# A change to a kernel

A Trainium2 kernel in Tile for eight cores. Each change is traced through the code before it is run; then its result is given, and at the end why.

## The inputs

From the reference program:

~~~python
D_MODEL = 1024
BATCH = 1
SEQ = 1024
DEPTH = 2
GRID_W = 64
CTX_LEN = 256
HEAD_DIM = 64
BLOCK = 128
WINDOW = 128
ATTN_SCALE = HEAD_DIM ** -0.5
ROPE_THETA = 10000.0
AXIS_FREQS = HEAD_DIM // 4
A_HEADS = 4
A_KV_HEADS = 2
B_HEADS = 4
B_KV_HEADS = 2
C_HEADS = 8
C_HEAD_DIM = 64
C_INNER = C_HEADS * C_HEAD_DIM
C_GROUPS = 2
C_STATE = 128
C_CONV = 5
C_CHUNK = 128
C_CONV_CH = C_INNER + 2 * C_GROUPS * C_STATE
MIX_WIDTH = (A_HEADS + B_HEADS) * HEAD_DIM + C_INNER
PROJ_SIZES = (A_HEADS * HEAD_DIM, A_KV_HEADS * HEAD_DIM, A_KV_HEADS * HEAD_DIM,
              B_HEADS * HEAD_DIM, B_KV_HEADS * HEAD_DIM, B_KV_HEADS * HEAD_DIM,
              C_INNER, C_CONV_CH, 2 * C_HEADS)
IN_COLS = sum(PROJ_SIZES)
D_FF = -(-8 * D_MODEL // (3 * 256)) * 256
DEEPNORM_ALPHA = (2 * DEPTH) ** 0.25
DEEPNORM_BETA = (8 * DEPTH) ** -0.25
LN_EPS = 1e-5
RMS_EPS = 1e-6
F32 = jnp.float32
kernel_name = 'hybrid_hymba_dit_prefix_block'
_drawn_inputs = setup_float32
def setup_float32(seed: int = 0) -> dict:
    key = jax.random.key(0)
    ks = jax.random.split(key, 23)
    nrm = lambda k, shape, scale: jax.random.normal(k, shape, F32) * scale
    dt0 = jnp.exp(jax.random.uniform(ks[13], (DEPTH, 2, C_HEADS), F32, math.log(1e-3), math.log(1e-1)))
    return {
        'x': nrm(ks[0], (BATCH, SEQ, D_MODEL), 1.0),
        'c': nrm(ks[1], (BATCH, D_MODEL), 1.0),
        'ctx': nrm(ks[2], (BATCH, CTX_LEN, D_MODEL), 1.0),
        'c_ctx': nrm(ks[3], (D_MODEL,), 1.0),
        'w_ada': nrm(ks[4], (DEPTH, D_MODEL, 6 * D_MODEL), 0.5 * D_MODEL ** -0.5),
        'b_ada': nrm(ks[5], (DEPTH, 6 * D_MODEL), 0.01),
        'w_in': nrm(ks[6], (DEPTH, D_MODEL, IN_COLS), D_MODEL ** -0.5),
        'sink': nrm(ks[7], (DEPTH, A_HEADS), 0.5),
        'q_gain': 1.0 + nrm(ks[8], (DEPTH, HEAD_DIM), 0.02),
        'k_gain': 1.0 + nrm(ks[9], (DEPTH, HEAD_DIM), 0.02),
        'conv_w': nrm(ks[10], (DEPTH, C_CONV, C_CONV_CH), C_CONV ** -0.5),
        'conv_b': nrm(ks[11], (DEPTH, C_CONV_CH), 0.01),
        'a_log': jnp.log(jax.random.uniform(ks[12], (DEPTH, 2, C_HEADS), F32, 1.0, 16.0)),
        'dt_bias': dt0 + jnp.log(-jnp.expm1(-dt0)),
        'd_skip': 1.0 + nrm(ks[14], (DEPTH, C_HEADS), 0.02),
        'gnorm_w': 1.0 + nrm(ks[15], (DEPTH, C_INNER), 0.02),
        'w_out': nrm(ks[16], (DEPTH, MIX_WIDTH, D_MODEL), DEEPNORM_BETA * MIX_WIDTH ** -0.5),
        'ln1_g': 1.0 + nrm(ks[17], (DEPTH, D_MODEL), 0.02),
        'ln1_b': nrm(ks[18], (DEPTH, D_MODEL), 0.01),
        'ln2_g': 1.0 + nrm(ks[19], (DEPTH, D_MODEL), 0.02),
        'ln2_b': nrm(ks[20], (DEPTH, D_MODEL), 0.01),
        'w_gu': nrm(ks[21], (DEPTH, D_MODEL, 2 * D_FF), D_MODEL ** -0.5),
        'w_down': nrm(ks[22], (DEPTH, D_FF, D_MODEL), DEEPNORM_BETA * D_FF ** -0.5),
    }
def setup_float32(seed=0):
    import zlib
    import numpy as np
    out = dict(_drawn_inputs(seed))
    spreads = {}
    factors = {'ctx': 8.0,
     'c_ctx': 4.588,
     'b_ada': 8.0,
     'sink': 64.0,
     'q_gain': 8.0,
     'k_gain': 8.0,
     'conv_b': 8.0,
     'd_skip': 35.859,
     'gnorm_w': 30.076,
     'ln1_b': 4.07,
     'ln2_b': 4.028}
    for name, (base, spread) in spreads.items():
        noise = np.random.default_rng([zlib.crc32(name.encode()), seed]).standard_normal(out[name].shape)
        drawn = base * np.exp(spread * noise) if base else spread * noise
        out[name] = __import__('jax').numpy.asarray(drawn.astype(out[name].dtype))
    for name, factor in factors.items():
        out[name] = (out[name] * factor).astype(out[name].dtype)
    return out
def setup_inputs():
    return {k: jnp.asarray(v).astype(jnp.bfloat16) for k, v in setup_float32(0).items()}
~~~

## The kernel

This version passes the check below. Parts that the changes do not touch are left out, as marked.

~~~python
import numpy as np
import ml_dtypes
import concourse.bass as bass
import concourse.tile as tile
from concourse import mybir
BF = mybir.dt.bfloat16
F32 = mybir.dt.float32
F16 = mybir.dt.float16
ACT = mybir.ActivationFunctionType
OP = mybir.AluOpType
AX = mybir.AxisListType
ALL = ("core_a", "core_b", "hbm")
GROUPS = [list(range(8))]
D = 1024
KT = 8
NX = 128
NC = 32
NT = NX + NC
FF = 2816
NFF = FF // 128
ALPHA = 4.0 ** 0.25
NEG = -30000.0
PAY = 644
SEND = 264
XW = 168
CW = 164
C0 = 132
def input_shard_spec():
    return {
        "x": (None, ALL, None),
        "ctx": (None, ALL, None),
        "c": (None, ALL),
        "c_ctx": (ALL,),
        "w_ada": (None, ALL, None),
    }
# ... lines 36 to 75 left out
def kernel(tc, ins, outs):
# ... lines 77 to 81 left out
    t_f16 = nc.inline_tensor(f16np, name="cst_f16")
    t_bf = nc.inline_tensor(bfnp, name="cst_bf")
    t_core = nc.inline_tensor(corenp, name="cst_core")
    t_edge = nc.inline_tensor(edgenp, name="cst_edge")
    pid = nc.partition_id()
    with ExitStack() as st:
        cp = st.enter_context(tc.sbuf_pool(name="const", bufs=1))
# ... lines 89 to 92 left out
        def bank(name, shape, dt=F32):
            return pp.tile(shape, dt, name=name, tag="a")
        def bank2(name, shape, dt=F32):
            return pq.tile(shape, dt, name=name, tag="s")
        SHARE = {"PT1": "ffT", "bk2": "ax", "hs2": "snd", "hs4": "snd",
                 "lnsq": "mixT", "lnxn": "uT", "xjk": "jk", "cjk": "jk", "xn_in": "xgf", "cn_in": "cgf",
                 "cdd0": "cdd", "cdd1": "cdd", "cto0": "cxde0", "cto1": "cxde1", "xto0": "xxde0", "xto1": "xxde1",
                 "qksq": "xgn", "lnm2": "qkrs", "m1": "lnvar", "fo0": "xgm0", "fo1": "xgm1", "rT": "xp"}
        def S(name, shape, dt=F16, bufs=None):
            tag = SHARE.get(name, name)
            if bufs is None:
                return sp.tile(shape, dt, name=name, tag=tag)
            return sp.tile(shape, dt, name=name, tag=tag, bufs=bufs)
        V, SC, PE, GP, SP = nc.vector, nc.scalar, nc.tensor, nc.gpsimd, nc.sync
        phase = {"pre": None, "ops": []}
        NOSYNC = mybir.DependencyInfo(mybir.DependencyClass.NoSync, mybir.DependencyReason.DATA)
        def act_phase(which):
            p = SC.preload_act_table(ACT.Silu) if which == "silu" else \
                SC.preload_act_table_set("natural_log_exp_and_others")
            for o in phase["ops"]:
                tc.add_manual_dep(p.ins, o.ins.name, NOSYNC, reason="phase")
            phase["pre"], phase["ops"] = p, []
        def TA(*a, **k):
            o = SC.activation(*a, **k)
            if phase["pre"] is not None:
                tc.add_manual_dep(o.ins, phase["pre"].ins.name, NOSYNC, reason="phase")
            phase["ops"].append(o)
            return o
        craw = cp.tile([128, 2], BF, name="craw")
        SC.dma_start(out=craw[:, 0:1], in_=ins["c"].rearrange("o k -> k o"))
        SC.dma_start(out=craw[:, 1:2], in_=ins["c_ctx"].rearrange("(k o) -> k o", o=1))
# ... lines 124 to 126 left out
        def wtile(name):
            return wp.tile([128, 4096], BF, name=name, tag="w")
        ada0 = wtile("ada0")
        SP.dma_start(out=ada0[:, 0:2048], in_=ins["w_ada"][0, :, 0:2048])
        cbf = cp.tile([128, 384], BF, name="cbf")
        SP.dma_start(out=cbf[:], in_=t_bf[:, :])
        stc = cp.tile([96, 128], BF, name="stc")
        SP.dma_start(out=stc[:], in_=ins["b_ada"].rearrange("l (j p) -> (l j) p", p=128))
        SP.dma_start(out=xin[:], in_=ins["x"][0])
        SP.dma_start(out=cin[:], in_=ins["ctx"][0])
        cf = cp.tile([128, 1024], F16, name="cf")
        ccore = cp.tile([128, 768], F16, name="ccore")
        cedge = cp.tile([128, 2], F32, name="cedge")
        IDB, BLK, MEANB = cbf[:, 0:128], cbf[:, 128:256], cbf[:, 256:384]
        ID, GT, LT, LE, GE, ONES, MEAN, PERM = (cf[:, k * 128:(k + 1) * 128] for k in range(8))
        COS, SIN, MLQ, MRQ, MLT, MRT = (ccore[:, k * 128:(k + 1) * 128] for k in range(6))
        sta = cp.tile([96, 128], BF, name="sta")
        stb = cp.tile([96, 128], BF, name="stb")
        bcr = cp.tile([128, 88], BF, name="bcr")
        def load_conv_params():
            for i, nm in enumerate(("conv_b", "ln1_g", "ln1_b", "ln2_g", "ln2_b", "gnorm_w")):
                n = 8 if nm == "gnorm_w" else 16
                SP.dma_start(out=sta[16 * i:16 * i + n, :], in_=ins[nm].rearrange("l (j p) -> (l j) p", p=128))
            SP.dma_start(out=stb[0:80, :], in_=ins["conv_w"].rearrange("l k (j p) -> (l k j) p", p=128))
            for i, nm in enumerate(("q_gain", "k_gain")):
                for hh in range(2):
                    SP.dma_start(out=stb[80 + 2 * i:82 + 2 * i, hh * 64:hh * 64 + 64], in_=ins[nm][:, :])
        def load_bcast():
            SP.dma_start(out=bcr[:, 0:8], in_=ins["sink"].rearrange("l h -> (l h)").partition_broadcast(128))
            SP.dma_start(out=bcr[:, 8:24], in_=ins["d_skip"].rearrange("l h -> (l h)").partition_broadcast(128))
            SP.dma_start(out=bcr[:, 24:56], in_=ins["a_log"].rearrange("l d h -> (l d h)").partition_broadcast(128))
            SP.dma_start(out=bcr[:, 56:88], in_=ins["dt_bias"].rearrange("l d h -> (l d h)").partition_broadcast(128))
        def load_in(l):
            w = ins["w_in"][l].rearrange("(o p) c -> p o c", p=128)
            def ld(name, parts):
                t = wtile(name)
                v = t[:].rearrange("p (o c) -> p o c", o=KT)
                for (dst, src, n) in parts:
                    SP.dma_start(out=v[:, :, dst:dst + n], in_=w[:, :, src:src + n])
                return v
            dtw = cp.tile([128, KT, 16], BF, name=f"dtw{l}")
            x0 = ld(f"win_x0_{l}", [(0, 1536, 512)])
            if l == 0:
                SP.dma_start(out=cf[:], in_=t_f16[:, :])
            x1 = ld(f"win_x1_{l}", [(0, 2048, 512)])
            if l == 0:
                load_conv_params()
            SP.dma_start(out=dtw[:], in_=w[:, :, 2560:2576])
            kv = ld(f"win_kv_{l}", [(0, 256, 256), (256, 768, 256)])
            if l == 0:
                SP.dma_start(out=ccore[:], in_=t_core[bass.ds(pid, 1), :, :].rearrange("o p f -> (o p) f"))
                SP.dma_start(out=cedge[:], in_=t_edge[bass.ds(pid, 1), :, :].rearrange("o p f -> (o p) f"))
                load_bcast()
            z = ld(f"win_z_{l}", [(0, 1024, 512)])
            qn = ld(f"win_q_{l}", [(0, 0, 256), (256, 512, 256)])
            return (x0, x1, kv, z, qn), dtw
        def load_out(l):
            w = ins["w_out"][l].rearrange("(o p) c -> p o c", p=128)
            r = []
            for i in range(2):
                t = wtile(f"wout{l}_{i}")
                SP.dma_start(out=t[:].rearrange("p (o c) -> p o c", o=4), in_=w[:, 4 * i:4 * i + 4, :])
                r.append(t[:].rearrange("p (o c) -> p o c", o=4))
            return r
        def load_gu(l, i):
            w = ins["w_gu"][l].rearrange("(o p) c -> p o c", p=128)
            t = wtile(f"wgu{l}_{i}")
            v = t[:].rearrange("p (o g c) -> p o g c", o=KT, g=2)
            for g in range(2):
                SP.dma_start(out=v[:, :, g, :], in_=w[:, :, g * FF + i * 256:g * FF + (i + 1) * 256])
            return v
        def load_dn(l, i):
            w = ins["w_down"][l].rearrange("(o p) c -> p o c", p=128)
            t = wtile(f"wdn{l}_{i}")
            n = min(4, NFF - 4 * i)
            v = t[:].rearrange("p (o c) -> p o c", o=4)
            SP.dma_start(out=v[:, 0:n, :], in_=w[:, 4 * i:4 * i + n, :])
            return v
        w_in0 = load_in(0)
        eps_ln = cp.tile([128, 1], F32, name="eps_ln")
        V.memset(eps_ln[:], 1e-5)
        eps_rms = cp.tile([128, 1], F32, name="eps_rms")
        V.memset(eps_rms[:], 1e-6)
        one_c = cp.tile([128, 1], F32, name="one_c")
        V.memset(one_c[:], 1.0)
        csl = cp.tile([128, 2], F16, name="csl")
        TA(csl[:], craw[:], ACT.Silu)
        modv = [cp.tile([128, 48, 2], F32, name=f"modv{l}") for l in range(2)]
        def ada_matmuls(ps, wt, wcol, j0, n):
            for j in range(n):
                PE.matmul(ps[:, (j0 + j) * 2:(j0 + j) * 2 + 2], wt[:, wcol + j * 128:wcol + (j + 1) * 128], csl[:],
                          start=True, stop=True)
        def gather(dst, src, name):
            with tc.collective(replica_groups=GROUPS, shared_outs=[dst[:]], sems=1) as cc:
                (recv,) = cc.sems
                inc = cc.remote_dma_broadcast_einops(dst[:], src, remote_sem=recv, repeat="R p f -> S p R f")
                cc.wait_inc(recv, inc, acquire=[dst[:]])
        def alltoall(dst, src, name):
            with tc.collective(replica_groups=GROUPS, shared_outs=[dst[:]], sems=1) as cc:
                (recv,) = cc.sems
                inc = cc.remote_dma_broadcast_einops(dst[:], src, remote_sem=recv, rearrange="R P S F -> S P R F")
                cc.wait_inc(recv, inc, acquire=[dst[:]])
        psm = bank("psm", [128, 96])
        ada_matmuls(psm, ada0, 0, 0, 16)
        m0 = cp.tile([128, 32], F32, name="m0")
        V.tensor_copy(m0[:], psm[:, 0:32])
        mg0 = cp.tile([128, 8, 32], F32, name="mg0")
        gather(mg0, m0[:], "mod0")
        pcols = cp.tile([128, 272], F32, name="pcols")
# ... lines 236 to 247 left out
        def PC(nm, l, i=0, n=1):
            base = {"cb": l * 8, "g1": 16 + l * 8, "b1": 32 + l * 8, "g2": 48 + l * 8, "b2": 64 + l * 8, "gn": 80 + l * 4,
                    "cw": 88 + l * 40, "qg": 168 + l, "kg": 170 + l, "ba": 172 + l * 48}[nm]
            return pcols[:, base + i:base + i + n]
        def finish_mod(l, j0, j1, gathered):
            n = j1 - j0
            sl = modv[l][:, j0:j1, :]
            V.tensor_reduce(sl.rearrange("p j w -> p (j w)"), gathered.rearrange("p r f -> p f r"), axis=AX.X, op=OP.add)
            V.tensor_tensor(sl, sl, PC("ba", l, j0, n).unsqueeze(2).to_broadcast([128, n, 2]), OP.add)
        finish_mod(0, 0, 16, mg0[:])
# ... lines 258 to 263 left out
        ppa = bank("ppa", [128, 176], BF)
        PE.transpose(ppa[:, 0:88], sta[0:88, :], IDB[0:88, 0:88])
        PE.transpose(ppa[:, 88:172], stb[0:84, :], IDB[0:84, 0:84])
        V.tensor_copy(pcols[:, 0:172], ppa[:, 0:172])
        bcf = cp.tile([128, 88], F32, name="bcf")
        V.tensor_copy(bcf[:], bcr[:])
        aneg_ = cp.tile([128, 32], F32, name="aneg")
        sinkf = [bcf[:, l * 4:l * 4 + 4] for l in range(2)]
        dskip = [bcf[:, 8 + l * 8:16 + l * 8] for l in range(2)]
        aneg = [aneg_[:, l * 16:l * 16 + 16] for l in range(2)]
        dtb = [bcf[:, 56 + l * 16:72 + l * 16] for l in range(2)]
        sinkc = cp.tile([128, 1], F32, name="sinkc")
        for h in range(4):
            V.tensor_copy(sinkc[32 * h:32 * h + 32, :], sinkf[0][32 * h:32 * h + 32, h:h + 1])
        pay = cp.tile([128, PAY], F16, name="pay")
        GP.memset(pay[:], 1.0)
        cvn = cp.tile([128, 2, 4, 65], F16, name="cvn")
        GP.memset(cvn[:], 1.0)
        upx = [cp.tile([128, 4, 128], F16, name=f"upx{b}") for b in range(2)]
        upc = [cp.tile([128, 4, NC], F16, name=f"upc{b}") for b in range(2)]
        aoc2 = [cp.tile([128, 2, 64], F16, name=f"aoc{b}") for b in range(2)]
        for b in range(2):
            GP.memset(upx[b][:], 0.0)
            GP.memset(upc[b][:], 0.0)
            GP.memset(aoc2[b][:], 0.0)
        def layer_norm_T(rT, nt, og, ob, xout, hout, modl):
            sq = S("lnsq", [128, KT, NT], BF)
            stp = bank("lnst", [128, 2, nt])
# ... lines 292 to 331 left out
        def fold_mod(name, l_ln, og, ob, l_mod, jsc, jsh):
            g = cp.tile([128, KT, 2], F32, name=name + "g")
            b = cp.tile([128, KT, 2], F32, name=name + "b")
            sc = modv[l_mod][:, jsc:jsc + 8, :]
            V.tensor_tensor(g[:], sc, PC(og, l_ln, 0, 8).unsqueeze(2).to_broadcast([128, KT, 2]), OP.mult)
            V.tensor_tensor(b[:], sc, PC(ob, l_ln, 0, 8).unsqueeze(2).to_broadcast([128, KT, 2]), OP.mult)
            V.tensor_tensor(b[:], b[:], modv[l_mod][:, jsh:jsh + 8, :], OP.add)
            return g, b
        def make_dg(l):
            dg = S("dg", [128, 5, KT, 128], BF)
            for k in range(KT):
                for tp in range(5):
                    V.tensor_scalar(dg[:, tp, k, :], IDB, PC("cw", l, tp * 8 + k), None, OP.mult)
            return dg
# ... lines 346 to 348 left out
        dg = make_dg(0)
        for l in range(2):
            last = l == 1
            nq = NX if last else NT
            (wx0, wx1, wkv, wz, wqn), wdt = w_in0 if l == 0 else load_in(l)
            if l == 0:
                ada1 = wtile("ada1")
                SP.dma_start(out=ada1[:], in_=ins["w_ada"][0, :, 2048:6144])
                ada2 = wtile("ada2")
                SP.dma_start(out=ada2[:], in_=ins["w_ada"][1, :, 0:4096])
                ada3 = wtile("ada3")
                SP.dma_start(out=ada3[:, 0:2048], in_=ins["w_ada"][1, :, 4096:6144])
            wo = load_out(l)
# ... lines 362 to 380 left out
            psv = bank("psv", [128, 272])
# ... lines 382 to 436 left out
            wq = wtile(f"wqp{l}")[:].rearrange("p (o c) -> p o c", o=KT)
# ... lines 438 to 490 left out
                def bcast(ap):
                    return ap.unsqueeze(2).to_broadcast([P, 8, 64])
# ... lines 493 to 508 left out
            def rms_rs(sq, nn, shape, tag):
                pms = bank("pms", shape)
                PE.matmul(pms[:], BLK, sq, start=True, stop=True)
                rs = S(tag, shape, F32)
                TA(rs[:], pms[:], ACT.Ln, bias=eps_rms[:])
                TA(rs[:], rs[:], ACT.Exp, scale=-0.5)
                return rs
# ... lines 516 to 527 left out
            qrs = rms_rs(qsq[:, :, 0:nq], nq, [128, 2, nq], "qkrs")
# ... lines 529 to 531 left out
            for br in range(2):
# ... lines 533 to 538 left out
                for g in range(2):
                    pr = slice(64 * g, 64 * g + 64)
                    V.tensor_tensor(upx[br][pr, 2 * g:2 * g + 2, :], qt1[pr], qt2[pr], OP.add)
                    if not last:
                        GP.tensor_copy(upc[br][pr, 2 * g:2 * g + 2, :], uq[pr, br, :, NX:NT])
            nk = 2 if last else 4
            bk = S(f"bk{nk}", [128, 8, nk * 64], BF)
            cst = bk if nk == 4 else S("bk4", [128, 8, 256], BF)
            seqs = [[("c", i) for i in range(8)] + [("x", i) for i in range(8)],
                    [("c", 7 - i) for i in range(8)] + [("x", 7 - i) for i in range(8)]]
            def slot(s, dr):
                kind, i = s
                if kind == "c":
                    return cst[:, i, (2 + dr) * 64:(3 + dr) * 64]
                return bk[:, i, dr * 64:(dr + 1) * 64]
            for dr in range(2):
                GP.memset(slot(seqs[dr][0], dr), 0.0)
            for s_ in range(15):
                for dr in range(2):
                    a, b = seqs[dr][s_], seqs[dr][s_ + 1]
                    kf = (2 if a[0] == "c" else 0) + dr
                    V.scalar_tensor_tensor(slot(b, dr), slot(a, dr), rvf[:, a[1], 128 + kf:129 + kf],
                                           rv[:, a[1], kf * 64:(kf + 1) * 64], OP.mult, OP.add)
            hs = S(f"hs{nk}", [128, 8, nk * 64], BF)
            alltoall(hs, bk[:], f"hs{l}")
            def ssd_diag(P, c0, r, tagp):
                dtaf = r["dtaf"]
                psg = bank("psg", [P, 2, P])
                for g in range(2):
                    PE.matmul(psg[:, g, :], uT[:, 4 + g, c0:c0 + P], uT[:, 6 + g, c0:c0 + P], start=True, stop=True)
                Ms, xds = [], []
                for dr, msk, lhs in ((0, LE, GT), (1, GE, LT)):
                    xd = S(tagp + f"xd{dr}", [P, 8, 64], F16)
                    GP.tensor_tensor(xd[:], r["xs3"], r["dt"][:, dr * 8:dr * 8 + 8].unsqueeze(2).to_broadcast([P, 8, 64]),
                                     OP.mult)
                    xds.append(xd)
                    gm = S(tagp + f"gm{dr}", [P, 2, P], BF)
                    V.tensor_tensor(gm[:], psg[:], msk[0:P, 0:P].unsqueeze(1).to_broadcast([P, 2, P]), OP.mult)
                    dd = S(tagp + f"dd{dr}", [P, 8, P], F16)
                    for h in range(8):
                        GP.tensor_scalar(dd[:, h, :], msk[0:P, 0:P], dtaf[:, dr * 8 + h:dr * 8 + h + 1], None, OP.mult)
                    E = S(tagp + f"E{dr}", [P, 8, P], BF)
                    step = 4 if P == 128 else 8
                    for h0 in range(0, 8, step):
                        ps = bank("pseg", [P, step, P])
                        PE.matmul(ps[:], lhs[0:P, 0:P], dd[:, h0:h0 + step, :], start=True, stop=True)
                        TA(E[:, h0:h0 + step, :], ps[:], ACT.Exp)
                    for g in range(2):
                        V.tensor_tensor(E[:, 4 * g:4 * g + 4, :], E[:, 4 * g:4 * g + 4, :],
                                        gm[:, g, :].unsqueeze(1).to_broadcast([P, 4, P]), OP.mult)
                    Ms.append(E)
                t3 = S(tagp + "t3", [P, 8, 64], BF)
                GP.tensor_tensor(t3[:], r["xs3"], dskip[l][0:P, :].unsqueeze(2).to_broadcast([P, 8, 64]), OP.mult)
                r["Ms"], r["t3"], r["xd"] = Ms, t3, xds
            def ssd_out(P, c0, r, hs, kf, tagp, szt, mixT, m0):
                ee = r["ee"]
                ts = [r["t3"]]
                for dr in range(2):
                    po = bank("poff", [P, 8, 64])
                    for g in range(2):
                        PE.matmul(po[:, 4 * g:4 * g + 4, :], uT[:, 6 + g, c0:c0 + P],
                                  hs[:, 4 * g:4 * g + 4, (kf + dr) * 64:(kf + dr) * 64 + 64], start=True, stop=True)
                    t = S(tagp + f"to{dr}", [P, 8, 64], BF)
                    V.tensor_tensor(t[:], po[:], ee[:, 16 + dr * 8:24 + dr * 8].unsqueeze(2).to_broadcast([P, 8, 64]), OP.mult)
                    ts.append(t)
                py = bank("py", [P, 8, 64])
                PE.matmul(py[:], ID[0:P, 0:P], ts[0][:], start=True, stop=False)
                for h in range(8):
                    for dr in range(2):
                        PE.matmul(py[:, h, :], r["Ms"][dr][:, h, :], r["xd"][dr][:, h, :], start=False, stop=False)
                PE.matmul(py[:], ID[0:P, 0:P], ts[1][:], start=False, stop=False)
                PE.matmul(py[:], ID[0:P, 0:P], ts[2][:], start=False, stop=True)
                g_ = S(tagp + "gf", [P, 512], F32)
                V.tensor_tensor(g_[:], py[:].rearrange("p h d -> p (h d)"), szt[:], OP.mult)
                ms = S(tagp + "ms", [P, 2], F32)
                jk = S(tagp + "jk", [P, 512], BF)
                for g in range(2):
                    SC.activation(jk[:, g * 256:g * 256 + 256], g_[:, g * 256:g * 256 + 256], ACT.Square,
                                  accum_out=ms[:, g:g + 1])
                TA(ms[:], ms[:], ACT.Ln, scale=1.0 / 256.0, bias=eps_rms[0:P, :])
                TA(ms[:], ms[:], ACT.Exp, scale=-0.5)
                gn = S(tagp + "gn", [P, 512], F16)
                for g in range(2):
                    V.tensor_scalar(gn[:, g * 256:g * 256 + 256], g_[:, g * 256:g * 256 + 256], ms[:, g:g + 1], None, OP.mult)
                pt = bank("ptg", [128, 4, P], F16)
                for i in range(4):
                    PE.transpose(pt[:, i, :], gn[:, i * 128:(i + 1) * 128], ID[0:P, 0:P])
                for i in range(4):
                    if i % 2:
                        SC.mul(mixT[:, 4 + i, m0:m0 + P], pt[:, i, :], PC("gn", l, i))
                    else:
                        V.tensor_scalar(mixT[:, 4 + i, m0:m0 + P], pt[:, i, :], PC("gn", l, i), None, OP.mult)
            mixT = S("mixT", [128, KT, NT], F16)
# ... lines 632 to 644 left out
            for br in range(2):
                nxt = 3 if br == 0 else 8
                def kx(t):
                    if br == 0:
                        return own[:, 0:128] if t == 1 else kw[:, 0 if t == 0 else 1, 0:128]
                    return kvg[:, t, 258:386]
                def vx(g, t):
                    if br == 0:
                        if t == 1:
                            return own[:, 128 + 65 * g:193 + 65 * g]
                        return kw[:, 0 if t == 0 else 1, 128 + 65 * g:193 + 65 * g]
                    return kvg[:, t, 386 + 65 * g:451 + 65 * g]
# ... lines 657 to 688 left out
                PT = S(f"PT{br}", [128, nxt + 2, 4, 128], F16)
# ... lines 690 to 757 left out
            ssd_diag(128, 0, rx, "x")
            if not last:
                ssd_diag(NC, C0, rc, "c")
# ... lines 761 to 763 left out
            if l == 0:
                psm1 = bank("psm", [128, 96])
                ada_matmuls(psm1, ada1, 0, 0, 32)
                psm2 = bank("psm", [128, 96])
                ada_matmuls(psm2, ada2, 0, 0, 32)
                ada_matmuls(psm2, ada3, 0, 32, 16)
                m1 = cp.tile([128, 160], F32, name="m1")
                V.tensor_copy(m1[:, 0:64], psm1[:, 0:64])
                V.tensor_copy(m1[:, 64:160], psm2[:])
                mg1 = wtile("mg1")[:, 0:2560].bitcast(F32).rearrange("p (r f) -> p r f", r=8)
# ... lines 774 to 781 left out
                foldA["in1"] = fold_mod("in1", 0, "g2", "b2", 1, 8, 0)
            def residual(rT, ps, mts, gate_j, xres, nt):
                for i, mt in enumerate(mts):
                    V.scalar_tensor_tensor(rT[:, mt, 0:NX], ps[:, i, 0:NX], modv[l][:, gate_j + mt, 0:1],
                                           xres[:, mt, 0:NX], OP.mult, OP.add)
                    if nt > NX:
                        V.scalar_tensor_tensor(rT[:, mt, NX:NT], ps[:, i, NX:NT], modv[l][:, gate_j + mt, 1:2],
                                               xres[:, mt, NX:NT], OP.mult, OP.add)
# ... lines 790 to 804 left out
            for i in range(11):
                wg = load_gu(l, i)
# ... lines 807 to 820 left out
            wd = [load_dn(l, i) for i in range(6)]
# ... lines 822 to 830 left out
            if not last:
                xT = S("xres", [128, KT, NT], F16, bufs=2)
# ... lines 833 to 848 left out
~~~

## The check

Each version is built for the chip and then run in the instruction-level simulator with its race detector on. The run must end, and the outputs must be finite and agree with the reference within bounds. A version can fail by a data race, a semaphore race, a deadlock, NaN or inf, wrong values, a read of memory that it has not written, or a refusal by the build. The simulator fills memory that was never written with NaN and refuses most reads of bytes that still belong to an earlier tile. Tile gives a tile its slot at its first write; tiles of one tag take their slots in the order in which the code first writes them, while other ready work may be reordered; a deadlock over slots is found when the kernel is built.

## Change 1, to the kernel above

~~~diff
--- before.py
+++ after.py
@@ -97,7 +97,7 @@
         SHARE = {"PT1": "ffT", "bk2": "ax", "hs2": "snd", "hs4": "snd",
                  "lnsq": "mixT", "lnxn": "uT", "xjk": "jk", "cjk": "jk", "xn_in": "xgf", "cn_in": "cgf",
                  "cdd0": "cdd", "cdd1": "cdd", "cto0": "cxde0", "cto1": "cxde1", "xto0": "xxde0", "xto1": "xxde1",
-                 "qksq": "xgn", "lnm2": "qkrs", "m1": "lnvar", "fo0": "xgm0", "fo1": "xgm1", "rT": "xp"}
+                 "qksq": "xgn", "lnm2": "qkrs", "wqp": "ffT", "mg1": "PT0", "m1": "lnvar", "fo0": "xgm0", "fo1": "xgm1", "rT": "xp"}
         def S(name, shape, dt=F16, bufs=None):
             tag = SHARE.get(name, name)
             if bufs is None:
@@ -142,67 +142,89 @@
         COS, SIN, MLQ, MRQ, MLT, MRT = (ccore[:, k * 128:(k + 1) * 128] for k in range(6))
         sta = cp.tile([96, 128], BF, name="sta")
         stb = cp.tile([96, 128], BF, name="stb")
+        stg4 = cp.tile([4, 128], BF, name="stg4")
         bcr = cp.tile([128, 88], BF, name="bcr")
-        def load_conv_params():
-            for i, nm in enumerate(("conv_b", "ln1_g", "ln1_b", "ln2_g", "ln2_b", "gnorm_w")):
-                n = 8 if nm == "gnorm_w" else 16
-                SP.dma_start(out=sta[16 * i:16 * i + n, :], in_=ins[nm].rearrange("l (j p) -> (l j) p", p=128))
-            SP.dma_start(out=stb[0:80, :], in_=ins["conv_w"].rearrange("l k (j p) -> (l k j) p", p=128))
+        for i, nm in enumerate(("conv_b", "ln1_g", "ln1_b", "ln2_g", "ln2_b", "gnorm_w")):
+            n = 8 if nm == "gnorm_w" else 16
+            SC.dma_start(out=sta[16 * i:16 * i + n, :], in_=ins[nm].rearrange("l (j p) -> (l j) p", p=128))
+        SC.dma_start(out=stb[0:80, :], in_=ins["conv_w"].rearrange("l k (j p) -> (l k j) p", p=128))
+        SYNC = mybir.DependencyInfo(mybir.DependencyClass.Sync, mybir.DependencyReason.DATA)
+        chain = {"prev": None, "gate": None}
+        def LD(out_, in_):
+            d = SP.dma_start(out=out_, in_=in_)
+            if chain["prev"] is not None:
+                tc.add_manual_dep(d.ins, chain["prev"].ins.name, NOSYNC, reason="stream")
+            if chain["gate"] is not None:
+                tc.add_manual_dep(d.ins, chain["gate"].ins.name, SYNC, reason="gate")
+                chain["gate"] = None
+            chain["prev"] = d
+        W = {}
+        def l_win(l, nm, parts):
+            def f():
+                w = ins["w_in"][l].rearrange("(o p) c -> p o c", p=128)
+                v = wtile(f"win_{nm}_{l}")[:].rearrange("p (o c) -> p o c", o=KT)
+                for (dst, src, n) in parts:
+                    LD(v[:, :, dst:dst + n], w[:, :, src:src + n])
+                W[nm, l] = v
+            return f
+        def l_dt(l):
+            def f():
+                t = cp.tile([128, KT, 16], BF, name=f"dtw{l}")
+                LD(t[:], ins["w_in"][l].rearrange("(o p) c -> p o c", p=128)[:, :, 2560:2576])
+                W["dt", l] = t
+            return f
+        def l_ada(nm, l, c0, n):
+            def f():
+                t = wtile(nm)
+                LD(t[:, 0:n], ins["w_ada"][l, :, c0:c0 + n])
+                W[nm] = t
+            return f
+        def l_out(l, i):
+            def f():
+                w = ins["w_out"][l].rearrange("(o p) c -> p o c", p=128)
+                v = wtile(f"wout{l}_{i}")[:].rearrange("p (o c) -> p o c", o=4)
+                LD(v, w[:, 4 * i:4 * i + 4, :])
+                W["out", l, i] = v
+            return f
+        def l_gu(l, i):
+            def f():
+                w = ins["w_gu"][l].rearrange("(o p) c -> p o c", p=128)
+                v = wtile(f"wgu{l}_{i}")[:].rearrange("p (o g c) -> p o g c", o=KT, g=2)
+                for g in range(2):
+                    LD(v[:, :, g, :], w[:, :, g * FF + i * 256:g * FF + (i + 1) * 256])
+                W["gu", l, i] = v
+            return f
+        def l_dn(l, i):
+            def f():
+                w = ins["w_down"][l].rearrange("(o p) c -> p o c", p=128)
+                n = min(4, NFF - 4 * i)
+                v = wtile(f"wdn{l}_{i}")[:].rearrange("p (o c) -> p o c", o=4)
+                LD(v[:, 0:n, :], w[:, 4 * i:4 * i + n, :])
+                W["dn", l, i] = v
+            return f
+        def l_gains():
             for i, nm in enumerate(("q_gain", "k_gain")):
                 for hh in range(2):
-                    SP.dma_start(out=stb[80 + 2 * i:82 + 2 * i, hh * 64:hh * 64 + 64], in_=ins[nm][:, :])
-        def load_bcast():
-            SP.dma_start(out=bcr[:, 0:8], in_=ins["sink"].rearrange("l h -> (l h)").partition_broadcast(128))
-            SP.dma_start(out=bcr[:, 8:24], in_=ins["d_skip"].rearrange("l h -> (l h)").partition_broadcast(128))
-            SP.dma_start(out=bcr[:, 24:56], in_=ins["a_log"].rearrange("l d h -> (l d h)").partition_broadcast(128))
-            SP.dma_start(out=bcr[:, 56:88], in_=ins["dt_bias"].rearrange("l d h -> (l d h)").partition_broadcast(128))
-        def load_in(l):
-            w = ins["w_in"][l].rearrange("(o p) c -> p o c", p=128)
-            def ld(name, parts):
-                t = wtile(name)
-                v = t[:].rearrange("p (o c) -> p o c", o=KT)
-                for (dst, src, n) in parts:
-                    SP.dma_start(out=v[:, :, dst:dst + n], in_=w[:, :, src:src + n])
-                return v
-            dtw = cp.tile([128, KT, 16], BF, name=f"dtw{l}")
-            x0 = ld(f"win_x0_{l}", [(0, 1536, 512)])
-            if l == 0:
-                SP.dma_start(out=cf[:], in_=t_f16[:, :])
-            x1 = ld(f"win_x1_{l}", [(0, 2048, 512)])
-            if l == 0:
-                load_conv_params()
-            SP.dma_start(out=dtw[:], in_=w[:, :, 2560:2576])
-            kv = ld(f"win_kv_{l}", [(0, 256, 256), (256, 768, 256)])
-            if l == 0:
-                SP.dma_start(out=ccore[:], in_=t_core[bass.ds(pid, 1), :, :].rearrange("o p f -> (o p) f"))
-                SP.dma_start(out=cedge[:], in_=t_edge[bass.ds(pid, 1), :, :].rearrange("o p f -> (o p) f"))
-                load_bcast()
-            z = ld(f"win_z_{l}", [(0, 1024, 512)])
-            qn = ld(f"win_q_{l}", [(0, 0, 256), (256, 512, 256)])
-            return (x0, x1, kv, z, qn), dtw
-        def load_out(l):
-            w = ins["w_out"][l].rearrange("(o p) c -> p o c", p=128)
-            r = []
-            for i in range(2):
-                t = wtile(f"wout{l}_{i}")
-                SP.dma_start(out=t[:].rearrange("p (o c) -> p o c", o=4), in_=w[:, 4 * i:4 * i + 4, :])
-                r.append(t[:].rearrange("p (o c) -> p o c", o=4))
-            return r
-        def load_gu(l, i):
-            w = ins["w_gu"][l].rearrange("(o p) c -> p o c", p=128)
-            t = wtile(f"wgu{l}_{i}")
-            v = t[:].rearrange("p (o g c) -> p o g c", o=KT, g=2)
-            for g in range(2):
-                SP.dma_start(out=v[:, :, g, :], in_=w[:, :, g * FF + i * 256:g * FF + (i + 1) * 256])
-            return v
-        def load_dn(l, i):
-            w = ins["w_down"][l].rearrange("(o p) c -> p o c", p=128)
-            t = wtile(f"wdn{l}_{i}")
-            n = min(4, NFF - 4 * i)
-            v = t[:].rearrange("p (o c) -> p o c", o=4)
-            SP.dma_start(out=v[:, 0:n, :], in_=w[:, 4 * i:4 * i + n, :])
-            return v
-        w_in0 = load_in(0)
+                    LD(stg4[2 * i:2 * i + 2, hh * 64:hh * 64 + 64], ins[nm][:, :])
+        def l_bcast():
+            LD(bcr[:, 0:8], ins["sink"].rearrange("l h -> (l h)").partition_broadcast(128))
+            LD(bcr[:, 8:24], ins["d_skip"].rearrange("l h -> (l h)").partition_broadcast(128))
+            LD(bcr[:, 24:56], ins["a_log"].rearrange("l d h -> (l d h)").partition_broadcast(128))
+            LD(bcr[:, 56:88], ins["dt_bias"].rearrange("l d h -> (l d h)").partition_broadcast(128))
+        def l_core():
+            LD(ccore[:], t_core[bass.ds(pid, 1), :, :].rearrange("o p f -> (o p) f"))
+            LD(cedge[:], t_edge[bass.ds(pid, 1), :, :].rearrange("o p f -> (o p) f"))
+        def l_cf():
+            LD(cf[:], t_f16[:, :])
+        def in_loads(l):
+            return {"x0": l_win(l, "x0", [(0, 1536, 512)]), "x1": l_win(l, "x1", [(0, 2048, 512)]),
+                    "kv": l_win(l, "kv", [(0, 256, 256), (256, 768, 256)]), "z": l_win(l, "z", [(0, 1024, 512)]),
+                    "q": l_win(l, "q", [(0, 0, 256), (256, 512, 256)]), "dt": l_dt(l)}
+        def pump(*fs):
+            for f in fs:
+                f()
+        IL = [in_loads(0), in_loads(1)]
+        pump(IL[0]["x0"])
         eps_ln = cp.tile([128, 1], F32, name="eps_ln")
         V.memset(eps_ln[:], 1e-5)
         eps_rms = cp.tile([128, 1], F32, name="eps_rms")
@@ -216,15 +238,22 @@
             for j in range(n):
                 PE.matmul(ps[:, (j0 + j) * 2:(j0 + j) * 2 + 2], wt[:, wcol + j * 128:wcol + (j + 1) * 128], csl[:],
                           start=True, stop=True)
+        gtile = cp.tile([1, 16], F32, name="gtile")
+        def mark():
+            g = GP.memset(gtile[0:1, 0:1], 0.0)
+            tc.keep_in_program_order(g)
+            chain["gate"] = g
         def gather(dst, src, name):
             with tc.collective(replica_groups=GROUPS, shared_outs=[dst[:]], sems=1) as cc:
                 (recv,) = cc.sems
                 inc = cc.remote_dma_broadcast_einops(dst[:], src, remote_sem=recv, repeat="R p f -> S p R f")
+                mark()
                 cc.wait_inc(recv, inc, acquire=[dst[:]])
         def alltoall(dst, src, name):
             with tc.collective(replica_groups=GROUPS, shared_outs=[dst[:]], sems=1) as cc:
                 (recv,) = cc.sems
                 inc = cc.remote_dma_broadcast_einops(dst[:], src, remote_sem=recv, rearrange="R P S F -> S P R F")
+                mark()
                 cc.wait_inc(recv, inc, acquire=[dst[:]])
         psm = bank("psm", [128, 96])
         ada_matmuls(psm, ada0, 0, 0, 16)
@@ -232,6 +261,7 @@
         V.tensor_copy(m0[:], psm[:, 0:32])
         mg0 = cp.tile([128, 8, 32], F32, name="mg0")
         gather(mg0, m0[:], "mod0")
+        pump(l_cf, IL[0]["x1"], l_gains, IL[0]["dt"], IL[0]["kv"])
         pcols = cp.tile([128, 272], F32, name="pcols")
         ppc = bank("ppc", [128, 96], BF)
         PE.transpose(ppc[:], stc[:], IDB[0:96, 0:96])
@@ -245,6 +275,10 @@
             PE.transpose(psc[:, k, :], cin[:, k * 128:(k + 1) * 128], IDB[0:NC, 0:NC])
         V.tensor_copy(xT[:, :, 0:NX], pst[:])
         SC.copy(xT[:, :, NX:NT], psc[:])
+        ppa = bank("ppa", [128, 176], BF)
+        PE.transpose(ppa[:, 0:88], sta[0:88, :], IDB[0:88, 0:88])
+        PE.transpose(ppa[:, 88:168], stb[0:80, :], IDB[0:80, 0:80])
+        V.tensor_copy(pcols[:, 0:168], ppa[:, 0:168])
         def PC(nm, l, i=0, n=1):
             base = {"cb": l * 8, "g1": 16 + l * 8, "b1": 32 + l * 8, "g2": 48 + l * 8, "b2": 64 + l * 8, "gn": 80 + l * 4,
                     "cw": 88 + l * 40, "qg": 168 + l, "kg": 170 + l, "ba": 172 + l * 48}[nm]
@@ -254,6 +288,13 @@
             sl = modv[l][:, j0:j1, :]
             V.tensor_reduce(sl.rearrange("p j w -> p (j w)"), gathered.rearrange("p r f -> p f r"), axis=AX.X, op=OP.add)
             V.tensor_tensor(sl, sl, PC("ba", l, j0, n).unsqueeze(2).to_broadcast([128, n, 2]), OP.add)
+        def make_dg(l):
+            dg = S("dg", [128, 5, KT, 128], BF)
+            for k in range(KT):
+                for tp in range(5):
+                    V.tensor_scalar(dg[:, tp, k, :], IDB, PC("cw", l, tp * 8 + k), None, OP.mult)
+            return dg
+        dg = make_dg(0)
         finish_mod(0, 0, 16, mg0[:])
         V.tensor_scalar(modv[0][:, 8:16, :], modv[0][:, 8:16, :], 1.0, None, OP.add)
         hT = S("hT", [128, KT, NT], F16, bufs=2)
@@ -261,10 +302,9 @@
             V.tensor_scalar(hT[:, k, 0:NX], xT[:, k, 0:NX], modv[0][:, 8 + k, 0:1], modv[0][:, k, 0:1], OP.mult, OP.add)
             SC.activation(hT[:, k, NX:NT], xT[:, k, NX:NT], ACT.Identity, scale=modv[0][:, 8 + k, 1:2],
                           bias=modv[0][:, k, 1:2])
-        ppa = bank("ppa", [128, 176], BF)
-        PE.transpose(ppa[:, 0:88], sta[0:88, :], IDB[0:88, 0:88])
-        PE.transpose(ppa[:, 88:172], stb[0:84, :], IDB[0:84, 0:84])
-        V.tensor_copy(pcols[:, 0:172], ppa[:, 0:172])
+        ppg = bank("ppg", [128, 4], BF)
+        PE.transpose(ppg[:], stg4[:], IDB[0:4, 0:4])
+        V.tensor_copy(pcols[:, 168:172], ppg[:])
         bcf = cp.tile([128, 88], F32, name="bcf")
         V.tensor_copy(bcf[:], bcr[:])
         aneg_ = cp.tile([128, 32], F32, name="aneg")
@@ -337,28 +377,13 @@
             V.tensor_tensor(b[:], sc, PC(ob, l_ln, 0, 8).unsqueeze(2).to_broadcast([128, KT, 2]), OP.mult)
             V.tensor_tensor(b[:], b[:], modv[l_mod][:, jsh:jsh + 8, :], OP.add)
             return g, b
-        def make_dg(l):
-            dg = S("dg", [128, 5, KT, 128], BF)
-            for k in range(KT):
-                for tp in range(5):
-                    V.tensor_scalar(dg[:, tp, k, :], IDB, PC("cw", l, tp * 8 + k), None, OP.mult)
-            return dg
         left = (pid + 7) % 8
         right = (pid + 1) % 8
         foldA = {}
-        dg = make_dg(0)
         for l in range(2):
             last = l == 1
             nq = NX if last else NT
-            (wx0, wx1, wkv, wz, wqn), wdt = w_in0 if l == 0 else load_in(l)
-            if l == 0:
-                ada1 = wtile("ada1")
-                SP.dma_start(out=ada1[:], in_=ins["w_ada"][0, :, 2048:6144])
-                ada2 = wtile("ada2")
-                SP.dma_start(out=ada2[:], in_=ins["w_ada"][1, :, 0:4096])
-                ada3 = wtile("ada3")
-                SP.dma_start(out=ada3[:, 0:2048], in_=ins["w_ada"][1, :, 4096:6144])
-            wo = load_out(l)
+            wx0, wx1, wkv, wdt = W["x0", l], W["x1", l], W["kv", l], W["dt", l]
             xp = S("xp", [128, KT, XW], F16)
             hal = S("hal", [128, KT, 4, 2], F16)
             for grp in ((0, 3), (3, 6), (6, 8)):
@@ -378,6 +403,11 @@
             V.tensor_copy(hal[:, :, 3, :], xp[:, :, C0 + 32:C0 + 34])
             hg = S("hg", [128, 8, 64], F16)
             gather(hg, hal[:].rearrange("p a b c -> p (a b c)"), f"halo{l}")
+            if l == 0:
+                pump(l_core, l_bcast, IL[0]["z"], IL[0]["q"])
+            else:
+                pump(l_out(1, 0), l_out(1, 1))
+            wz, wqn = W["z", l], W["q", l]
             psv = bank("psv", [128, 272])
             for (a, b, w, c0, n) in ((256, 272, wdt, 0, 16), (0, 128, wkv, 128, 128), (128, 256, wkv, 384, 128)):
                 for k in range(KT):
@@ -434,7 +464,7 @@
                     for tp in range(5):
                         PE.matmul(ps[:, i, :], dg[:, tp, ct, :], xp[:, ct, tp:tp + CW], start=(tp == 0), stop=(tp == 4))
                     TA(uT[:, ct, :], ps[:, i, :], ACT.Silu, bias=PC("cb", l, ct))
-            wq = wtile(f"wqp{l}")[:].rearrange("p (o c) -> p o c", o=KT)
+            wq = S("wqp", [128, KT, 512], BF)
             for br in range(2):
                 V.tensor_copy(wq[:, :, br * 256:br * 256 + 256].rearrange("p o (i g d) -> p o i g d", i=2, g=2),
                               wqn[:, :, br * 256:br * 256 + 256].rearrange("p o (g i d) -> p o i g d", i=2, g=2))
@@ -506,6 +536,10 @@
             rvf = S("rv", [128, 8, SEND // 2], F32)
             alltoall(rvf, sndf[:], f"st{l}")
             rv = rvf[:].bitcast(BF)
+            if l == 0:
+                pump(l_ada("ada1", 0, 2048, 4096))
+            else:
+                pump(l_gu(1, 0))
             def rms_rs(sq, nn, shape, tag):
                 pms = bank("pms", shape)
                 PE.matmul(pms[:], BLK, sq, start=True, stop=True)
@@ -525,6 +559,10 @@
             V.tensor_copy(pay[:, 516:580].rearrange("p (b f) -> p b f", b=2), uk[:, :, NX:NT])
             kvg = S("kvg", [128, 8, PAY], F16)
             gather(kvg, pay[:], f"kv{l}")
+            if l == 0:
+                pump(l_ada("ada2", 1, 0, 4096), l_ada("ada3", 1, 4096, 2048), l_out(0, 0))
+            else:
+                pump(l_gu(1, 1), l_gu(1, 2))
             qrs = rms_rs(qsq[:, :, 0:nq], nq, [128, 2, nq], "qkrs")
             gq = S("gq8", [128, 1], F32)
             V.tensor_scalar(gq[:], PC("qg", l), 0.125, None, OP.mult)
@@ -540,27 +578,7 @@
                     pr = slice(64 * g, 64 * g + 64)
                     V.tensor_tensor(upx[br][pr, 2 * g:2 * g + 2, :], qt1[pr], qt2[pr], OP.add)
                     if not last:
-                        GP.tensor_copy(upc[br][pr, 2 * g:2 * g + 2, :], uq[pr, br, :, NX:NT])
-            nk = 2 if last else 4
-            bk = S(f"bk{nk}", [128, 8, nk * 64], BF)
-            cst = bk if nk == 4 else S("bk4", [128, 8, 256], BF)
-            seqs = [[("c", i) for i in range(8)] + [("x", i) for i in range(8)],
-                    [("c", 7 - i) for i in range(8)] + [("x", 7 - i) for i in range(8)]]
-            def slot(s, dr):
-                kind, i = s
-                if kind == "c":
-                    return cst[:, i, (2 + dr) * 64:(3 + dr) * 64]
-                return bk[:, i, dr * 64:(dr + 1) * 64]
-            for dr in range(2):
-                GP.memset(slot(seqs[dr][0], dr), 0.0)
-            for s_ in range(15):
-                for dr in range(2):
-                    a, b = seqs[dr][s_], seqs[dr][s_ + 1]
-                    kf = (2 if a[0] == "c" else 0) + dr
-                    V.scalar_tensor_tensor(slot(b, dr), slot(a, dr), rvf[:, a[1], 128 + kf:129 + kf],
-                                           rv[:, a[1], kf * 64:(kf + 1) * 64], OP.mult, OP.add)
-            hs = S(f"hs{nk}", [128, 8, nk * 64], BF)
-            alltoall(hs, bk[:], f"hs{l}")
+                        V.tensor_copy(upc[br][pr, 2 * g:2 * g + 2, :], uq[pr, br, :, NX:NT])
             def ssd_diag(P, c0, r, tagp):
                 dtaf = r["dtaf"]
                 psg = bank("psg", [P, 2, P])
@@ -569,14 +587,14 @@
                 Ms, xds = [], []
                 for dr, msk, lhs in ((0, LE, GT), (1, GE, LT)):
                     xd = S(tagp + f"xd{dr}", [P, 8, 64], F16)
-                    GP.tensor_tensor(xd[:], r["xs3"], r["dt"][:, dr * 8:dr * 8 + 8].unsqueeze(2).to_broadcast([P, 8, 64]),
+                    V.tensor_tensor(xd[:], r["xs3"], r["dt"][:, dr * 8:dr * 8 + 8].unsqueeze(2).to_broadcast([P, 8, 64]),
                                      OP.mult)
                     xds.append(xd)
                     gm = S(tagp + f"gm{dr}", [P, 2, P], BF)
                     V.tensor_tensor(gm[:], psg[:], msk[0:P, 0:P].unsqueeze(1).to_broadcast([P, 2, P]), OP.mult)
                     dd = S(tagp + f"dd{dr}", [P, 8, P], F16)
                     for h in range(8):
-                        GP.tensor_scalar(dd[:, h, :], msk[0:P, 0:P], dtaf[:, dr * 8 + h:dr * 8 + h + 1], None, OP.mult)
+                        V.tensor_scalar(dd[:, h, :], msk[0:P, 0:P], dtaf[:, dr * 8 + h:dr * 8 + h + 1], None, OP.mult)
                     E = S(tagp + f"E{dr}", [P, 8, P], BF)
                     step = 4 if P == 128 else 8
                     for h0 in range(0, 8, step):
@@ -588,7 +606,7 @@
                                         gm[:, g, :].unsqueeze(1).to_broadcast([P, 4, P]), OP.mult)
                     Ms.append(E)
                 t3 = S(tagp + "t3", [P, 8, 64], BF)
-                GP.tensor_tensor(t3[:], r["xs3"], dskip[l][0:P, :].unsqueeze(2).to_broadcast([P, 8, 64]), OP.mult)
+                V.tensor_tensor(t3[:], r["xs3"], dskip[l][0:P, :].unsqueeze(2).to_broadcast([P, 8, 64]), OP.mult)
                 r["Ms"], r["t3"], r["xd"] = Ms, t3, xds
             def ssd_out(P, c0, r, hs, kf, tagp, szt, mixT, m0):
                 ee = r["ee"]
@@ -628,6 +646,34 @@
                         SC.mul(mixT[:, 4 + i, m0:m0 + P], pt[:, i, :], PC("gn", l, i))
                     else:
                         V.tensor_scalar(mixT[:, 4 + i, m0:m0 + P], pt[:, i, :], PC("gn", l, i), None, OP.mult)
+            ssd_diag(128, 0, rx, "x")
+            if not last:
+                ssd_diag(NC, C0, rc, "c")
+            nk = 2 if last else 4
+            bk = S(f"bk{nk}", [128, 8, nk * 64], BF)
+            cst = bk if nk == 4 else S("bk4", [128, 8, 256], BF)
+            seqs = [[("c", i) for i in range(8)] + [("x", i) for i in range(8)],
+                    [("c", 7 - i) for i in range(8)] + [("x", 7 - i) for i in range(8)]]
+            def slot(s, dr):
+                kind, i = s
+                if kind == "c":
+                    return cst[:, i, (2 + dr) * 64:(3 + dr) * 64]
+                return bk[:, i, dr * 64:(dr + 1) * 64]
+            for dr in range(2):
+                GP.memset(slot(seqs[dr][0], dr), 0.0)
+            for s_ in range(15):
+                for dr in range(2):
+                    a, b = seqs[dr][s_], seqs[dr][s_ + 1]
+                    kf = (2 if a[0] == "c" else 0) + dr
+                    V.scalar_tensor_tensor(slot(b, dr), slot(a, dr), rvf[:, a[1], 128 + kf:129 + kf],
+                                           rv[:, a[1], kf * 64:(kf + 1) * 64], OP.mult, OP.add)
+            hs = S(f"hs{nk}", [128, 8, nk * 64], BF)
+            alltoall(hs, bk[:], f"hs{l}")
+            if l == 0:
+                pump(l_out(0, 1), l_gu(0, 0), l_gu(0, 1))
+            else:
+                pump(l_gu(1, 3), l_gu(1, 4))
+            wo = [W["out", l, 0], W["out", l, 1]]
             mixT = S("mixT", [128, KT, NT], F16)
             kw = S("kw", [128, 2, 258], F16)
             V.tensor_copy(kw[:, 0, :], kvg[:, bass.ds(left, 1), 0:258].rearrange("p o f -> p (o f)"))
@@ -755,22 +801,19 @@
                     hc0 = S("hc0", [128, 2, NC], F16)
                     SC.copy(hc0[:], ptc[:, :, 0, :])
                     V.tensor_tensor(mixT[:, 2 * br:2 * br + 2, NX:NT], ptc[:, :, 1, :], hc0[:], OP.add)
-            ssd_diag(128, 0, rx, "x")
-            if not last:
-                ssd_diag(NC, C0, rc, "c")
             ssd_out(128, 0, rx, hs, 0, "x", sz, mixT, 0)
             if not last:
                 ssd_out(NC, C0, rc, hs, 2, "c", szc, mixT, NX)
             if l == 0:
                 psm1 = bank("psm", [128, 96])
-                ada_matmuls(psm1, ada1, 0, 0, 32)
+                ada_matmuls(psm1, W["ada1"], 0, 0, 32)
                 psm2 = bank("psm", [128, 96])
-                ada_matmuls(psm2, ada2, 0, 0, 32)
-                ada_matmuls(psm2, ada3, 0, 32, 16)
+                ada_matmuls(psm2, W["ada2"], 0, 0, 32)
+                ada_matmuls(psm2, W["ada3"], 0, 32, 16)
                 m1 = cp.tile([128, 160], F32, name="m1")
                 V.tensor_copy(m1[:, 0:64], psm1[:, 0:64])
                 V.tensor_copy(m1[:, 64:160], psm2[:])
-                mg1 = wtile("mg1")[:, 0:2560].bitcast(F32).rearrange("p (r f) -> p r f", r=8)
+                mg1 = S("mg1", [128, 8, 160], F32)
                 gather(mg1, m1[:], "mod1")
                 finish_mod(0, 16, 48, mg1[:, :, 0:64])
                 finish_mod(1, 0, 48, mg1[:, :, 64:160])
@@ -803,7 +846,9 @@
             act_phase("silu")
             ffT = S("ffT", [128, NFF, NT], F16)
             for i in range(11):
-                wg = load_gu(l, i)
+                if ("gu", l, i) not in W:
+                    pump(l_gu(l, i))
+                wg = W["gu", l, i]
                 for j in range(2):
                     ps = bank("psgu", [128, 2, nq])
                     for gg in range(2):
@@ -818,7 +863,8 @@
             GP.tensor_scalar(ax2[:, :, 0:nq], x1[:, :, 0:nq], ALPHA, None, OP.mult)
             if not last:
                 dg = make_dg(1)
-            wd = [load_dn(l, i) for i in range(6)]
+            pump(*[l_dn(l, i) for i in range(6)])
+            wd = [W["dn", l, i] for i in range(6)]
             rT2 = S("rT", [128, KT, NT], F16)
             for mts in ((0, 1, 2), (3, 4, 5), (6, 7)):
                 ps = bank("psd", [128, len(mts), nq])
@@ -829,6 +875,7 @@
                 residual(rT2, ps, mts, 40, ax2, nq)
             og, ob = (lambda k: PC("g2", l, k)), (lambda k: PC("b2", l, k))
             if not last:
+                pump(*[IL[1][k] for k in ("x0", "x1", "dt", "kv", "z", "q")])
                 xT = S("xres", [128, KT, NT], F16, bufs=2)
                 hT = S("hT", [128, KT, NT], F16, bufs=2)
                 layer_norm_T(rT2, nq, og, ob, xT, hT, foldA["in1"])
~~~

### Trace

1. The diff, in its order.
 - SHARE: `wqp` joins tag `ffT`, `mg1` joins tag `PT0`.
 - Loads: new tile `stg4`. `sta` and `stb[0:80]` now load from the scalar queue. The other loads become closures that only run under `pump`. `LD` adds NoSync edges and one Sync "gate" edge.
 - `gtile` and `mark()`: a memset inside each collective, between send and `wait_inc`.
 - `pump(l_cf, x1, l_gains, dt, kv)` after the mod0 gather.
 - `ppa` narrowed to columns 0:168 and moved up; `make_dg` moved up; `ppg` fills columns 168:172.
 - Loop head: takes `W[...]`; the old ada and out loads are removed.
 - After the halo gather: `pump(l_core, l_bcast, z, q)` for l = 0.
 - `wq` moves from tag `w` to an `S` tile; several GP ops become V ops.
 - `ssd_diag` moves before the `bk` chain; ada, out and gu pumps follow the later collectives.
 - `mg1` becomes an `S` tile; gu and dn go through `W`; layer 1 input loads come at the end of layer 0.

2. Tag sizes. `wqp` is 8·512·2 = 8192 B. Tag `ffT` already holds `PT1` at (8+2)·4·128·2 = 10240 B and `ffT` at 22·160·2 = 7040 B, so its slot does not grow. `mg1` is 8·160·4 = 5120 B; `PT0` is 5·4·128·2 = 5120 B. First writes per layer go wqp, PT1, ffT, and PT0, mg1, next PT0. The q projection uses `wq` before scores produce PT1, and attention uses PT0 before `mg1`. Space and order agree.

3. Parameter columns. Is a column of `pcols` read before it is written? `make_dg` reads "cw" at 88 + l·40 + tp·8 + k; for l = 0 that runs 88 to 127, and layer 1 ends at 167. `V.tensor_copy(pcols[:, 0:168], ppa[:, 0:168])` now stands before `dg = make_dg(0)`. Columns 168..171 come from `ppg`, whose source `stg4` gets four [2,64] pieces from `l_gains`, pumped earlier: rows 0:2 and 2:4, columns 0:64 and 64:128, so all [4,128] is filled. "qg" and "kg" are read inside the layer loop. The transposes read `sta[0:88]` and `stb[0:80]`, rows that the scalar DMAs fill: 5·16+8 = 88, and 2·5·8 = 80. These reads are covered.

4. Gates. Can an LD wait for a memset that itself waits for that LD? The mod0 mark needs only `m0`, from `ada0`, `csl` and PE; `ada0` is a plain earlier DMA. The next LD, `cf`, carries the gate. The halo mark needs `hal`, from x0, x1 and `hT`; all were pumped before it. Its gated LD is `ccore`. For state, kv and hs the next gated loads are ada1, ada2 and wout0_1, none of which their own send reads. The printed edges run forward, so no cycle appears in them. The memset's program order behind the send is left to `keep_in_program_order`, whose inside is not printed.

5. Slots of tag `w`. New order of first writes: ada0, x0, x1, kv, z, q, ada1, ada2, ada3, out0_0, out0_1, gu0_0, gu0_1. The pool's count is on a left-out line. Before, q through wqp0 gave q, ada1..3, two wouts and wqp: 7 tiles overlapping. Now ada1 through gu0_1 is also 7, with wqp gone from the tag. If gu0_1 has to wait, ada1's readers are the psm1 matmuls, which need ada1 and `csl`, not gu0_1. In layer 1, x0 through q go first and wout1 may reuse x0 and x1 after the input projection. No slot cycle is visible.

6. Every moved load must still precede its first reader.
 - `cf` is pumped after mod0. Printed readers come later.
 - kv, dt: pumped before the loop; z, q: pumped before `wz, wqn = ...`.
 - `W["out", 0, 0]` is filled after the kv gather, `W["out", 0, 1]` after hs, then `wo` is taken.
 - W["gu", 0, 0] and 1 are pumped; i = 2..10 fall into the `not in W` branch. Layer 1 pre-pumps 0..4, then 5..10 load on demand.
 - dn: all six are pumped before `wd`.
 - `bcr`: the only writer is `l_bcast`, whose only call is `pump(l_core, l_bcast, IL[0]["z"], IL[0]["q"])`, inside `for l in range(2)` after `gather(hg, ...)`.

7. Who reads `bcr`? Just after `ppg`, and unchanged by the diff, stand `bcf = cp.tile([128, 88], F32, name="bcf")` and `V.tensor_copy(bcf[:], bcr[:])`. This is before the loop. In the old code `load_in(0)` ran `load_bcast()` well before this line, so all 88 columns were loaded. Could the copy have moved too? The hunk header `-261,10 +302,9` leaves a shift of 40, and the next hunk `-337 +377` has the same 40, so nothing between them changed. The copy remains above the loop.

8. Can Tile order it the other way? Dependencies follow the traced order: the copy is traced as a read with no earlier write, and the four loads into `bcr` come later as writes after a read. They must wait for the copy, and the gate puts them behind the halo mark as well. So the copy reads 88 columns that nothing has written; `bcr` has no first write from which to get its slot. If it were let through, `sinkf`, `dskip`, `aneg` and `dtb` would all be views or products of unwritten NaN, never refreshed after the load.

9. Remaining places. The GP-to-V moves use SBUF operands on VectorE, and `upc` is copied in F16; legal. `ssd_diag` before `bk` reads `rx`, `uT`, `dskip[l]`, all traced by then. Its bodies' inputs from ssd_dt and ssd_local are left out. No second certain fault shows.

10. Ranking. The read of `bcr` before its only writes is certain on every schedule and comes early, before the layer loop. A build-time complaint or a NaN downstream would be other faces of the same fault; the most direct one is a read of unwritten memory. The forecast is failure by that read.

Verdict before the run: it reads memory that it has not written, or goes out of bounds (chance of passing: 4 in 100).

### Result

The version read memory that it had not written, or went out of bounds.

~~~text
concourse.bass_interp.WorkerFailure: Worker process crashed during simulation: 1 (exit code 1), 3 (exit code 1), 4 (exit code 1), 5 (exit code 1), 6 (exit code 1), 7 (exit code 1), 8 (exit code 1)
Worker 1 raised RuntimeError: Attempt to read data for sbuf tensor bcr_136 (id: 18) accessed memory that's uninitialized
(The other workers' errors are in this exception's `raised`, and on stderr.)
~~~

## Trying a fix

Steps 6 to 8 found it: worker 1's bcr_136 is bcr, copied into bcf before the loop, while l_bcast first runs after halo0. The repair must trace its four loads before the copy, so l_bcast joins the pump after mod0, where stg4 is already loaded.

~~~diff
--- before.py
+++ after.py
@@ -262,5 +262,5 @@
         mg0 = cp.tile([128, 8, 32], F32, name="mg0")
         gather(mg0, m0[:], "mod0")
-        pump(l_cf, IL[0]["x1"], l_gains, IL[0]["dt"], IL[0]["kv"])
+        pump(l_cf, IL[0]["x1"], l_gains, l_bcast, IL[0]["dt"], IL[0]["kv"])
         pcols = cp.tile([128, 272], F32, name="pcols")
         ppc = bank("ppc", [128, 96], BF)
@@ -405,5 +405,5 @@
             gather(hg, hal[:].rearrange("p a b c -> p (a b c)"), f"halo{l}")
             if l == 0:
-                pump(l_core, l_bcast, IL[0]["z"], IL[0]["q"])
+                pump(l_core, IL[0]["z"], IL[0]["q"])
             else:
                 pump(l_out(1, 0), l_out(1, 1))
~~~

All 88 columns of bcr gain their writes before the copy, which then waits for them. No tile or slot is added; ccore still takes the halo gate and cf the mod0 gate. The risk is a second fault hidden until now: a left-out reader of ccore or cedge before l_core, or a race in the new gates and shared tags. A pass is likely but not certain. Chance of passing: 80 in 100.

The patched version passed the check.

The pass confirms that `bcr` was the only fault the check meets. The patch, not run on a chip, cures it: the four loads now precede the copy. It gives up a small part of the change, the place of these loads behind the halo mark, and puts them ahead of `dt` and `kv` in the `LD` chain. Loading `bcr` from the scalar queue beside `sta` would be another place, untested.

## Why change 1 failed

The rule is that Tile takes dependencies from the order in which the code issues accesses: a read waits for writes issued before it, and writes issued later wait for the read. Before the change, `w_in0 = load_in(0)` called `load_bcast()` above the copy and so protected it.

A chip would be harmed too (not run): by the code, `bcf` would be copied from whatever the bytes of `bcr` in SBUF held, and sink, `d_skip`, `a_log` and `dt_bias` would never reach it.

The trace in hindsight. The forecast was right. Steps 6 to 8 decided it.

The copy is also printed as a context line of the hunk `-261,10 +302,9`, which bears out step 7. Step 8 goes too far in "`bcr` has no first write from which to get its slot": the four later loads write `bcr`, and the version was built and simulated as far as the read.

Step 5 rested on a slot count on a left-out line, and step 4 on the unprinted inside of `keep_in_program_order`. The patched version keeps the gates, the tags and the order of first writes in tag `w`, and passes, which settles both doubts for the simulator.

To carry over. When loads are turned into deferred closures, find for each destination tile the first place where its closure is called and compare it with the first reader in code order, above all readers that stand as unchanged context before a loop.
